# A change to a kernel

A Trainium2 kernel in raw Bass. Each change is traced through the code before it is run; then its result is given, and at the end why.

## The inputs

From the reference program:

~~~python
D_MODEL = 1024
BATCH = 1
SEQ = 512
DEPTH = 1
DEC_BATCH = 1
DEC_SEQ = 32
PAST_LEN = 256
CHUNK = 64
Q_BLOCK = 128
HEAD_DIM = 64
N_HEADS_A = 8
N_HEADS_B = 8
WIDTH_A = N_HEADS_A * HEAD_DIM
WIDTH_B = N_HEADS_B * HEAD_DIM
IDX_HEADS = 8
IDX_DIM = 64
TOPK_MAX = 256
ROPE_THETA = 500000.0
EPS = 1e-6
NEG_INF = -1e30
D_IN = 4 * WIDTH_A + IDX_HEADS * IDX_DIM + IDX_DIM + IDX_HEADS + 4 * WIDTH_B + 2 * D_MODEL
kernel_name = "dsa_stickbreaking_gated_hybrid_step"
_drawn_inputs = setup_inputs
def setup_inputs(seed: int = 0) -> dict:
    key = jax.random.key(seed)
    ks = jax.random.split(key, 16)
    nrm = lambda k, shape, scale: jax.random.normal(k, shape, jnp.float32) * scale
    return {
        "x_prompt": nrm(ks[0], (BATCH, SEQ, D_MODEL), 1.0),
        "x_sample": nrm(ks[1], (DEC_BATCH, DEC_SEQ, D_MODEL), 1.0),
        "cache_a_k": nrm(ks[2], (DEPTH, DEC_BATCH, PAST_LEN, N_HEADS_A, HEAD_DIM), 1.0),
        "cache_a_v": nrm(ks[3], (DEPTH, DEC_BATCH, PAST_LEN, N_HEADS_A, HEAD_DIM), 1.0),
        "cache_idx_k": nrm(ks[4], (DEPTH, DEC_BATCH, PAST_LEN, IDX_DIM), 1.0),
        "cache_b_k": nrm(ks[5], (DEPTH, DEC_BATCH, PAST_LEN, N_HEADS_B, HEAD_DIM), 1.0),
        "cache_b_v": nrm(ks[6], (DEPTH, DEC_BATCH, PAST_LEN, N_HEADS_B, HEAD_DIM), 1.0),
        "norm_g": 1.0 + nrm(ks[7], (DEPTH, D_MODEL), 0.02),
        "w_in": nrm(ks[8], (DEPTH, D_MODEL, D_IN), D_MODEL ** -0.5),
        "q_norm_g": 1.0 + nrm(ks[9], (DEPTH, HEAD_DIM), 0.02),
        "k_norm_g": 1.0 + nrm(ks[10], (DEPTH, HEAD_DIM), 0.02),
        "idx_k_norm_g": 1.0 + nrm(ks[11], (DEPTH, IDX_DIM), 0.02),
        "w_a_out": nrm(ks[12], (DEPTH, WIDTH_A, D_MODEL), WIDTH_A ** -0.5),
        "w_b_out": nrm(ks[13], (DEPTH, WIDTH_B, D_MODEL), WIDTH_B ** -0.5),
        "w_o": nrm(ks[14], (DEPTH, D_MODEL, D_MODEL), D_MODEL ** -0.5),
    }
def setup_inputs(seed=0):
    import zlib
    import numpy as np
    out = dict(_drawn_inputs(seed))
    spreads = {}
    factors = {'cache_b_k': 3.033, 'norm_g': 2.844, 'q_norm_g': 8.0, 'idx_k_norm_g': 2.759}
    for name, (base, spread) in spreads.items():
        noise = np.random.default_rng([zlib.crc32(name.encode()), seed]).standard_normal(out[name].shape)
        drawn = base * np.exp(spread * noise) if base else spread * noise
        out[name] = __import__('jax').numpy.asarray(drawn.astype(out[name].dtype))
    for name, factor in factors.items():
        out[name] = (out[name] * factor).astype(out[name].dtype)
    return out
~~~

## The kernel

This version passes the check below. Parts that the changes do not touch are left out, as marked.

~~~python
from contextlib import ExitStack
import numpy as np
import concourse.bass as bass
from concourse import mybir
F32 = mybir.dt.float32
F32R = mybir.dt.float32r
BF16 = mybir.dt.bfloat16
ALU = mybir.AluOpType
ACT = mybir.ActivationFunctionType
AX = mybir.AxisListType
P = 128
D = 1024
KC = D // P
SEQ, DEC, PAST = 512, 32, 256
NT = SEQ + DEC
HALF_NT = NT // 2
H, HD = 8, 64
PAIRS = H // 2
W = H * HD
EC = W // P
# ... lines 21 to 23 left out
SKEYS = PAST + DEC
KEYS = SEQ + SKEYS
EPS = 1e-6
NEG = -1e30
TAKEN = -3e38
ROT = HD // 4
HR = ROT // 2
UC = 256
XSLOT = [0, 1, 3, 4, 0]
TILES = [(0, P), (P, P), (2 * P, P), (3 * P, P), (SEQ, DEC)]
QA, KA, VA, UA, QI = (W * i for i in range(5))
KI = QI + W
WI = KI + HD
QB = WI + H
KB, VB, UB = QB + W, QB + 2 * W, QB + 3 * W
# ... lines 39 to 44 stand in the diff
UNITS = [("kw", "kw"), ("qi0", "tm"), ("qi1", "tm"), ("vb0", "tm"), ("vb1", "tm"), ("kb0", "tm"),
         ("kb1", "tm"), ("qb0", "fm"), ("qb1", "fm"), ("ka0", "tm"), ("ka1", "tm"), ("qa0", "tm"),
         ("qa1", "tm"), ("va0", "tm"), ("va1", "tm"), ("ua0", "fm"), ("ua1", "fm"), ("ub0", "fm"),
         ("ub1", "fm")]
COL = {"kw": KI, "qi": QI, "vb": VB, "kb": KB, "qb": QB, "ka": KA, "qa": QA, "va": VA, "ua": UA, "ub": UB}
U = {name: i for i, (name, _) in enumerate(UNITS)}
N_PROJ = len(UNITS)
for _d in range(D // P):
    UNITS += [(f"gate{_d}", "gate"), (f"mix{_d}", "mix")]
UNITS += [(f"out{_o}", "out") for _o in range(D // UC)]
GROUPS = []
FIRST_GROUP, LAST_GROUP = {}, {}
for _u in range(N_PROJ):
    _kind = UNITS[_u][1]
    FIRST_GROUP[_u] = len(GROUPS)
    if _kind == "tm":
        GROUPS += [(_u, t) for t in range(5)]
    elif _kind == "kw":
        GROUPS += [(_u, (0, h)) for h in range(2)]
    else:
        GROUPS += [(_u, (f, h)) for f in range(UC // P) for h in range(2)]
    LAST_GROUP[_u] = len(GROUPS) - 1
BANK = []
for _g, (_u, _) in enumerate(GROUPS):
# ... lines 69 to 74 left out
    return sum(32 if UNITS[v][1] in ("gate", "mix") else 16 for v in range(u % 2, u + 1, 2))
# ... lines 76 to 88 left out
A_ITEMS = range(15, 28)
ITEM_BANK = [3 + n - 23 if n >= 23 else n % 6 for n in range(len(ITEMS))]
ITEM_ON_ACT = [n >= 7 and (15 <= n < 23 or n % 2 == 0) for n in range(len(ITEMS))]
def by_act(n):
    return sum(ITEM_ON_ACT[:n])
def by_dve(n):
    return n - by_act(n)
# ... lines 96 to 98 left out
def n_keys(b):
    return SKEYS if b == "s" else P * (b + 1)
def build(nc, x_prompt, x_sample, cache_a_k, cache_a_v, cache_idx_k, cache_b_k, cache_b_v, norm_g, w_in,
# ... lines 102 to 104 left out
    with ExitStack() as ctx:
# ... lines 106 to 120 left out
        vals = sb("vals", 7 * W)[:, :].rearrange("p (t n) -> p t n", t=7)
        at_q = place[0]
        q_flat = sb("q_flat", H * NT)[:, :]
        qT = q_flat[:, 0:H * SEQ].rearrange("p (h n) -> p h n", h=H)
        qS = q_flat[:, H * SEQ:H * NT].rearrange("p (h n) -> p h n", h=H)
        at_k = place[0]
        kT = sb("kT", PAIRS * KEYS)[:, :].rearrange("p (c n) -> p c n", c=PAIRS)
# ... lines 128 to 130 left out
        wk = sb("wk", 5 * PACK)[:, :].rearrange("p (s n) -> p s n", s=5)
        oT = sb("oT", 2 * PAIRS * NT)[:, :].rearrange("p (c n) -> p c n", c=2 * PAIRS)
        bias = sb("bias", PACK)[:, :]
        bias_s = sb("bias_s", SKEYS)[:, :]
        bias_r = sb("bias_r", SKEYS)[:, :]
# ... lines 136 to 138 left out
        ident = sb("ident", P)[:, :]
# ... lines 140 to 155 left out
        mx = sb("mx", 8)[:, :]
        nmx = sb("nmx", 8)[:, :]
        esum = sb("esum", 8)[:, :]
        rsum = sb("rsum", 8)[:, :]
        assert place[0] <= nc.sbuf_usable_end, (place[0], nc.sbuf_usable_end)
        ohi = sb_at("ohi", 2 * PAIRS * NT, F32R, at_v)[:, :].rearrange("p (c n) -> p c n", c=2 * PAIRS)
        olo = sb_at("olo", 2 * PAIRS * NT, F32R, at_v + 8 * PAIRS * NT)[:, :].rearrange("p (c n) -> p c n", c=2 * PAIRS)
        assert at_v + 16 * PAIRS * NT <= at_tm
        res = sb_at("res", 5 * D, F32, at_v)[:, :].rearrange("p (t n) -> p t n", t=5)
        u = tm.rearrange("p t n -> p (t n)")[:, 0:H * NT].rearrange("p (c n) -> p c n", c=H)
        mhi = sb_at("mhi", KC * NT, F32R, at_tm)[:, :].rearrange("p (c n) -> p c n", c=KC)
        mlo = sb_at("mlo", KC * NT, F32R, at_tm + 4 * KC * NT)[:, :].rearrange("p (c n) -> p c n", c=KC)
        iq_flat = sb_at("iq_flat", H * NT, F32R, at_q)[:, :]
        iqT = iq_flat[:, 0:H * SEQ].rearrange("p (h n) -> p h n", h=H)
        iqS = iq_flat[:, H * SEQ:H * NT].rearrange("p (h n) -> p h n", h=H)
# ... lines 171 to 176 stand in the diff
        ps = PS[:, :].rearrange("p (b n) -> p b n", b=8)
        flat = PS[:, :]
        x_in = [sem(f"x_in{t}") for t in range(5)]
        const_in = sem("const_in")
        gx_in = sem("gx_in")
        x_lo_pool = sem("x_lo_pool")
        cache_i_in = sem("cache_i_in")
        cache_bk_in = sem("cache_bk_in")
        cache_bv_in = sem("cache_bv_in")
        cache_ak_in = sem("cache_ak_in")
# ... lines 187 to 190 left out
        w_lo = sem("w_lo")
# ... lines 192 to 201 left out
        group_done = sem("group_done")
        group_out = sem("group_out")
# ... lines 204 to 208 left out
        item_done = sem("item_done")
        item_act = sem("item_act")
        item_hi = sem("item_hi")
        q_zero = sem("q_zero")
        item_dve = sem("item_dve")
# ... lines 214 to 223 left out
        lg_done, mx_done, e_done, p_done, pt_done, pt_out, av_done, av_out = (
            sem(n) for n in ("lg_done", "mx_done", "e_done", "p_done", "pt_done", "pt_out", "av_done", "av_out"))
        u_sig, ou_done, os_done, o_hi, o_lo = (sem(n) for n in ("u_sig", "ou_done", "os_done", "o_hi", "o_lo"))
        gates_done, gates_sig, mix_done, mix_used, mixed, m_hi, m_lo = (
            sem(n) for n in ("gates_done", "gates_sig", "mix_done", "mix_used", "mixed", "m_hi", "m_lo"))
        y_done, y_out = sem("y_done"), sem("y_out")
        st_ki, st_kb, st_vb, st_ka, st_va, st_y = (sem(n) for n in ("st_ki", "st_kb", "st_vb", "st_ka", "st_va", "st_y"))
        act_chain, dve_chain, pool_chain = sem("act_chain"), sem("dve_chain"), sem("pool_chain")
        def u_group(g):
            name, (f, h) = UNITS[GROUPS[g][0]][0], GROUPS[g][1]
            c = (4 if name[1] == "b" else 0) + 2 * int(name[2]) + f
            return u[:, c, HALF_NT * h:HALF_NT * (h + 1)], ps[:, BANK[g], 0:HALF_NT]
        def wview(buf, uu):
            return buf[:, uu % 2, 0:unit_cols(uu)].rearrange(
                "p (c n) -> p c n", c=2 * EC if UNITS[uu][1] == "mix" else KC)
# ... lines 239 to 256 left out
        def _(sp):
            def load_unit(uu):
                if uu >= 2:
                    sp.wait_ge(w_lo, uu - 1)
                name, kind = UNITS[uu]
                dst, ready = wview(raw, uu), raw_ready[uu % 2]
                if kind in ("tm", "fm"):
                    c = COL[name[:2]] + UC * int(name[2])
                    sp.dma_start(dst, wi_v[:, :, c:c + UC]).then_inc(ready, 16)
                elif kind == "kw":
                    sp.dma_start(dst, wi_v[:, :, KI:KI + KW]).then_inc(ready, 16)
                elif kind == "gate":
                    c = P * int(name[4:])
                    sp.dma_start(dst[:, :, 0:P], wi_v[:, :, GA + c:GA + c + P]).then_inc(ready, 16)
                    sp.dma_start(dst[:, :, P:UC], wi_v[:, :, GB + c:GB + c + P]).then_inc(ready, 16)
                elif kind == "mix":
                    c = P * int(name[3:])
                    sp.dma_start(dst[:, 0:EC, :], wa_v[:, :, c:c + P]).then_inc(ready, 16)
                    sp.dma_start(dst[:, EC:2 * EC, :], wb_v[:, :, c:c + P]).then_inc(ready, 16)
                else:
                    c = UC * int(name[3:])
                    sp.dma_start(dst, wo_v[:, :, c:c + UC]).then_inc(ready, 16)
# ... lines 279 to 295 left out
            sp.dma_start(vals[:, 4:6, :], cached(cache_b_v)).then_inc(cache_bv_in, 16)
# ... lines 297 to 302 left out
            sp.wait_ge(group_out, LAST_GROUP[U["vb1"]] + 1)
            sp.wait_ge(sample_rows, sample_units("vb1"))
            sp.dma_start(rows_p(new_b_v_p), vals[:, 0:4, :]).then_inc(st_vb, 16)
            sp.dma_start(rows_s(new_b_v_s), vals[0:DEC, 6, :]).then_inc(st_vb, 16)
            load_unit(U["qb0"])
            load_unit(U["qb1"])
            sp.wait_ge(group_out, LAST_GROUP[U["kb1"]] + 1)
# ... lines 310 to 316 left out
            sp.dma_start(vals[:, 4:6, :], cached(cache_a_v)).then_inc(cache_av_in, 16)
            load_unit(U["ua0"])
            sp.wait_ge(k_rows, 1)
            sp.dma_start(rows_p(new_a_k_p), tm[:, 0:4, W:2 * W]).then_inc(st_ka, 16)
# ... lines 321 to 337 left out
            for g in range(20):
                o, t = divmod(g, 5)
                sp.wait_ge(y_out, g + 1)
                dst, n = (yp[:, t, :], P) if t < 4 else (ys, DEC)
# ... lines 342 to 346 left out
        def _(pe):
            PASSES = ((0, 0), (0, 1), (1, 0))
            xpart, wpart = (xhi, xlo), (whi, wlo)
# ... lines 350 to 360 left out
            def group(g):
                uu, part = GROUPS[g]
                if g == FIRST_GROUP[uu]:
                    pe.wait_ge(w_lo, uu + 1)
                if g == 1:
                    pe.wait_ge(x_lo, 3)
                if group_evacuated_before(g):
                    pe.wait_ge(group_out, group_evacuated_before(g))
                bank = ps[:, BANK[g], :]
                if UNITS[uu][1] == "tm" and part == 4:
                    pe.wait_ge(x_st, 1)
                    for c in range(KC):
                        for b in range(2):
                            mm = pe.matmul(bank[0:2 * DEC, 0:UC], xst[:, c, :], wview(wpart[b], uu)[:, c, :],
                                           start=(c + b == 0), stop=(c + b == KC))
                    mm.then_inc(group_done, 1)
                    return
                k = 0
                for c in range(KC):
                    for a, b in PASSES:
                        w = wview(wpart[b], uu)[:, c, :]
                        if UNITS[uu][1] == "tm":
                            t0, n = TILES[part]
                            out, lhsT, rhs = bank[0:n, 0:UC], xpart[a][:, c, t0:t0 + n], w
                        else:
                            f, h = part
                            m = KW if UNITS[uu][1] == "kw" else P
                            out, lhsT = bank[0:m, 0:HALF_NT], w[:, P * f:P * f + m]
                            rhs = xpart[a][:, c, HALF_NT * h:HALF_NT * (h + 1)]
                        mm = pe.matmul(out, lhsT, rhs, start=(k == 0), stop=(k == 23))
                        k += 1
                mm.then_inc(group_done, 1)
# ... lines 393 to 436 left out
            pe.wait_ge(item_act, by_act(I_ITEMS.stop))
            pe.wait_ge(item_dve, by_dve(I_ITEMS.stop))
            for h in range(H):
                for n in range(len(SCORED) * h, len(SCORED) * (h + 1)):
# ... lines 441 to 443 left out
                    m, q, k0 = (DEC, iqS[:, h, :], SEQ) if b == "s" else (P, iqT[:, h, P * b:P * b + P], 0)
                    for c in range(2):
                        mm = pe.matmul(ps[0:m, n % 6, 0:n_keys(b)], q, ikT[:, c, k0:k0 + n_keys(b)],
                                       start=(c == 0), stop=(c == 1))
                    mm.then_inc(dot_done, 1)
# ... lines 449 to 458 left out
            pe.wait_ge(group_out, LAST_GROUP[U["qb1"]] + 1)
            pe.wait_ge(item_act, by_act(B_ITEMS.stop))
            pe.wait_ge(item_dve, by_dve(B_ITEMS.stop))
            pe.wait_ge(cache_bv_in, 16)
            pe.wait_ge(q_zero, 1)
            def z(s):
# ... lines 465 to 476 left out
                else:
                    for b in range(3):
                        kn = P if b < 2 else DEC
                        for p in range(PAIRS):
                            o = base + 256 * b + 64 * p
                            last = pe.matmul(flat[0:kn, o:o + 64], kT[:, p, SEQ + P * b:SEQ + P * b + kn],
                                             q_flat[:, H * SEQ + 64 * p:H * SEQ + 64 * p + 64],
                                             start=(p == 0 and b != 1), stop=True,
                                             skip_group_check=True)
# ... lines 486 to 490 left out
            def cumulate(s):
                pe.wait_ge(lm_done, s + 1)
                base = 1536 * (s % 2)
                for L in (Lhi, Llo):
# ... lines 495 to 504 left out
                    else:
                        for b in range(3):
                            kn = P if b < 2 else DEC
# ... lines 508 to 516 left out
            def weigh(s, probs, ready, out_ready, done, sample_col):
                pe.wait_ge(ready, s + 1)
                if s % 2 == 0 and s >= 2:
                    pe.wait_ge(out_ready, s // 2)
                if s < H:
                    r = HD * (s % 2)
                    for j in range(4):
                        last = pe.matmul(ps[r:r + HD, 6, P * j:SEQ], vals[:, j, HD * s:HD * s + HD],
                                         probs[:, KOFF[j]:KOFF[j] + SEQ - P * j], start=(j == 0), stop=(j == 3),
                                         skip_group_check=True)
                else:
                    for h in range(H):
                        r = HD * (h % 2)
                        for b in range(3):
                            kn = P if b < 2 else DEC
                            c = sample_col(h, b)
                            last = pe.matmul(ps[r:r + HD, 6, DEC * (h // 2):DEC * (h // 2) + DEC],
                                             vals[0:kn, 4 + b, HD * h:HD * h + HD], probs[0:kn, c:c + DEC],
                                             start=(b == 0), stop=(b == 2), skip_group_check=True)
                last.then_inc(done, 1)
            g = FIRST_GROUP[U["ka0"]]
            for s in range(11):
                for part in range(2):
                    group(g)
# ... lines 541 to 545 left out
                if s >= 2:
                    weigh(s - 2, wk[:, 3 + s % 2, :], a_done, pv_out, pv_done, lambda h, b: 256 * b + DEC * h)
            pe.wait_ge(pv_out, 5)
            for g in range(g, LAST_GROUP[U["va0"]] + 1):
                group(g)
            unit("va1")
            pe.wait_ge(k_rows, 1)
            pe.wait_ge(cache_ak_in, 16)
            for n in A_ITEMS:
                if ITEMS[n] == ("aq", 0):
                    pe.wait_ge(q_rows, 1)
                    pe.wait_ge(group_out, LAST_GROUP[U["va1"]] + 1)
# ... lines 558 to 631 stand in the diff
                pe.wait_ge(w_lo, uu + 1)
                if d >= 1:
                    pe.wait_ge(mix_used, d)
                for br in range(2):
                    for h in range(2):
                        k = 0
                        for c in range(EC):
                            for a, b in PASSES:
                                mm = pe.matmul(ps[:, 4 + 2 * br + h, 0:HALF_NT], wview(wpart[b], uu)[:, EC * br + c, :],
                                               opart[a][:, EC * br + c, HALF_NT * h:HALF_NT * (h + 1)],
                                               start=(k == 0), stop=(k == 11))
                                k += 1
                mm.then_inc(mix_done, 1)
            mpart = (mhi, mlo)
            def out_group(g, chunks):
                o, t = divmod(g, 5)
                uu = N_PROJ + 2 * (D // P) + o
                t0, n = TILES[t]
                for c in chunks:
                    if t < 4:
                        for a, b in PASSES:
                            mm = pe.matmul(ps[0:n, g % 8, 0:UC], mpart[a][:, c, t0:t0 + n], wview(wpart[b], uu)[:, c, :],
                                           start=(c + a + b == 0), stop=(c == KC - 1 and a == 1))
                    else:
                        for b in range(2):
                            mm = pe.matmul(ps[0:2 * DEC, g % 8, 0:UC], xst[:, c, :], wview(wpart[b], uu)[:, c, :],
# ... lines 658 to 661 left out
            pe.wait_ge(w_lo, N_PROJ + 2 * (D // P) + 1)
# ... lines 663 to 665 left out
            for g in range(3):
                out_group(g, [KC - 1]).then_inc(y_done, 1)
            pe.wait_ge(mix_used, D // P)
            pe.wait_ge(m_st, 1)
            for g in range(3, 20):
                o, t = divmod(g, 5)
                if t == 0:
                    pe.wait_ge(w_lo, N_PROJ + 2 * (D // P) + o + 1)
                if g >= 8:
                    pe.wait_ge(y_out, g - 7)
                out_group(g, range(KC)).then_inc(y_done, 1)
        @block.scalar
        def _(act):
            chain = [0]
            def link(ins):
                chain[0] += 1
                ins.then_inc(act_chain, 1)
                act.wait_ge(act_chain, chain[0])
            def w_high(uu):
                act.wait_ge(raw_ready[uu % 2], raw_count(uu))
                if uu >= 2:
                    v = uu - 2
                    if v < N_PROJ:
                        act.wait_ge(group_done, LAST_GROUP[v] + 1)
                    elif UNITS[v][1] == "gate":
                        act.wait_ge(gates_done, (v - N_PROJ) // 2 + 1)
                    elif UNITS[v][1] == "mix":
                        act.wait_ge(mix_done, (v - N_PROJ) // 2 + 1)
                    else:
                        act.wait_ge(y_done, 5 * (v - N_PROJ - 2 * (D // P) + 1))
                n = unit_cols(uu)
                act.activation(whi[:, uu % 2, 0:n], raw[:, uu % 2, 0:n], ACT.Copy).then_inc(w_hi, 1)
            for t, (t0, n) in enumerate(TILES):
# ... lines 699 to 701 left out
                act.activation(wk[0:n, 2, 0:D], tm[0:n, t, :], ACT.Square, accum_out=xss[0:n, t:t + 1]).then_inc(x_sq, 1)
            w_high(0)
            for t, (t0, n) in enumerate(TILES):
                act.wait_ge(x_g, t + 1)
                act.activation(xhi[:, :, t0:t0 + n], wk[:, XSLOT[t], 0:KC * n].rearrange("p (c n) -> p c n", c=KC),
                               ACT.Copy).then_inc(x_hi, 1)
            w_high(1)
            def evacuate(g, high=True):
                uu, part = GROUPS[g]
                name = UNITS[uu][0]
                act.wait_ge(group_done, g + 1)
# ... lines 713 to 724 left out
                else:
                    t, (t0, n) = part, TILES[part]
                    c = UC * int(name[2])
                    if name[0] == "v":
                        dst = vals[0:n, t if t < 4 else 6, c:c + UC]
                    else:
                        c += W if name[:2] == "ka" else 0
                        dst = tm[0:n, t, c:c + UC]
# ... lines 733 to 744 left out
                ins.then_inc(group_out, 1)
# ... lines 746 to 750 left out
            def item(n):
                if not ITEM_ON_ACT[n]:
                    return
                item_out(act, n).then_inc(item_act, 1)
# ... lines 755 to 773 left out
            act.activation(tm[0:DEC, 4, W:W + KW], v[0:DEC, 4, :], ACT.Copy).then_inc(kw_out, 1)
# ... lines 775 to 828 left out
            def weights(s):
# ... lines 830 to 833 left out
                for n, c, w in ([(P, 0, PACK)] if s < H else [(P, 0, 512), (DEC, 512, 256)]):
                    last = act.activation(wk[0:n, 3 + s % 2, c:c + w], flat[0:n, base + c:base + c + w], ACT.Exp)
                last.then_inc(a_done, 1)
            g = FIRST_GROUP[U["ka0"]]
            due = None
            for s in range(11):
                for part in range(2):
                    if not (s < 2 and part):
                        evacuate(g, high=False)
                    if g == LAST_GROUP[GROUPS[g][0]]:
                        due = GROUPS[g][0] + 2
                    g += 1
                    if part == 0 and s < 9:
                        softplus(s)
                    if s == 0 and part == 0:
                        w_high(U["qb1"] + 2)
                if 1 <= s <= 9:
                    weights(s - 1)
                if due is not None:
                    w_high(due)
                    due = None
            evacuate_unit("va0", 2)
# ... lines 856 to 899 stand in the diff
            for k in range(4):
                c = (4, 6, 0, 2)[k]
                act.wait_ge(os_done, k + 1)
                act.activation(ohi[:, c:c + 2, :], oT[:, c:c + 2, :], ACT.Copy).then_inc(o_hi, 1)
            for d in range(D // P):
                act.wait_ge(gates_done, d + 1)
                if d == 0:
                    act.wait_ge(o_lo, 4)
                else:
                    act.wait_ge(mixed, d)
                for f in range(2):
                    last = act.activation(sg[:, f, :].rearrange("p (a n) -> p a n", a=2),
                                          ps[:, 2 * f:2 * f + 2, 0:HALF_NT], ACT.Sigmoid)
                last.then_inc(gates_sig, 1)
                w_high(N_PROJ + 2 * d + 2)
                act.wait_ge(mixed, d + 1)
                act.activation(mhi[:, d, :], sg[:, 2, :], ACT.Copy).then_inc(m_hi, 1)
                w_high(N_PROJ + 2 * d + 3)
            for o in range(D // UC):
# ... lines 919 to 924 left out
                act.activation(low_part[0:DEC, :], ps[DEC:2 * DEC, g % 8, 0:UC], ACT.Copy).then_inc(y_low, 1)
        @block.vector
        def _(dve):
            chain = [0]
            def link(ins):
                chain[0] += 1
                ins.then_inc(dve_chain, 1)
                dve.wait_ge(dve_chain, chain[0])
            def w_low(uu):
                dve.wait_ge(w_hi, uu + 1)
                n = unit_cols(uu)
                dve.tensor_tensor(wlo[:, uu % 2, 0:n], raw[:, uu % 2, 0:n], whi[:, uu % 2, 0:n].bitcast(F32),
                                  ALU.subtract).then_inc(w_lo, 1)
            def x_scale(t):
                t0, n = TILES[t]
                dve.wait_ge(x_rs, t + 1)
                dve.tensor_scalar(tm[0:n, t, :], tm[0:n, t, :], xrs[0:n, t:t + 1], None, ALU.mult).then_inc(x_scaled, 1)
            def x_gain(t):
# ... lines 943 to 947 left out
                dst = wk[:, XSLOT[t], 0:KC * n].rearrange("p (c n) -> p c n", c=KC)
                dve.tensor_tensor(dst, src, gx.unsqueeze(2).to_broadcast([P, KC, n]), ALU.mult).then_inc(x_g, 1)
# ... lines 950 to 998 left out
            dve.wait_ge(group_out, LAST_GROUP[U["qi1"]] + 1)
# ... lines 1000 to 1006 left out
            def item(n):
# ... lines 1008 to 1023 left out
                last.then_inc(item_dve, 1)
            w_low(4)
            for n in I_ITEMS:
# ... lines 1027 to 1041 left out
                last.then_inc(item_dve, 1)
# ... lines 1043 to 1046 left out
            for n, (h, b) in enumerate(DOTS):
# ... lines 1048 to 1050 left out
                if h == 0:
                    dve.tensor_scalar(scores(b), r, w, None, ALU.mult).then_inc(acc_done, 1)
                else:
                    dve.wait_ge(acc_done, n - 3)
                    dve.scalar_tensor_tensor(scores(b), r, w, scores(b), ALU.mult, ALU.add).then_inc(acc_done, 1)
# ... lines 1056 to 1137 left out
            def weighed(s, done, out, c):
                dve.wait_ge(done, s + 1)
                if s < H:
                    dve.tensor_copy(oT[:, c + s // 2, 0:SEQ], ps[:, 6, :]).then_inc(out, 1)
                else:
                    dve.tensor_copy(oT[:, c:c + PAIRS, SEQ:NT],
                                    ps[:, 6, 0:PAIRS * DEC].rearrange("p (c n) -> p c n", c=PAIRS)).then_inc(out, 1)
            g = FIRST_GROUP[U["ka0"]]
            for s in range(11):
                if s < 2:
# ... lines 1148 to 1150 left out
                    dve.wait_ge(group_done, g + 2)
                    dve.tensor_copy(tm[:, t, W:W + UC], ps[:, BANK[g + 1], 0:UC]).then_inc(group_out, 1)
# ... lines 1153 to 1163 left out
                if s == 5:
                    dve.wait_ge(group_out, LAST_GROUP[U["ka1"]] + 1)
# ... lines 1166 to 1176 left out
                for _ in range(2):
                    if g <= LAST_GROUP[U["qa1"]] and g == LAST_GROUP[GROUPS[g][0]]:
                        w_low(GROUPS[g][0] + 2)
                    g += 1
            dve.wait_ge(group_out, LAST_GROUP[U["qa1"]] + 1)
            dve.wait_ge(sample_rows, sample_units("qa1"))
            norm_sums(0, 0, nq_ss)
            norm_sums(0, 1, nq_ss)
            for half in range(2):
                norm_scale(0, half, nq_rs)
                norm_gain(0, half, 0)
            norm_rotate(0, q_rows)
# ... lines 1189 to 1239 stand in the diff
                dve.wait_ge(u_sig, k + 1)
                dve.tensor_tensor(oT[:, c:c + 2, :], oT[:, c:c + 2, :], sgu[:, c:c + 2, :], ALU.mult).then_inc(os_done, 1)
            for k in range(4):
                c = (4, 6, 0, 2)[k]
                dve.wait_ge(o_hi, k + 1)
                dve.tensor_tensor(olo[:, c:c + 2, :], oT[:, c:c + 2, :], ohi[:, c:c + 2, :].bitcast(F32),
                                  ALU.subtract).then_inc(o_lo, 1)
            for d in range(D // P):
                w_low(N_PROJ + 2 * d + 2)
                dve.wait_ge(mix_done, d + 1)
                dve.wait_ge(gates_sig, d + 1)
                for f in range(2):
                    v = sg[:, f, :].rearrange("p (a n) -> p a n", a=2)
                    last = dve.tensor_tensor(v, v, ps[:, 4 + 2 * f:6 + 2 * f, 0:HALF_NT], ALU.mult)
# ... lines 1254 to 1257 left out
                dve.tensor_tensor(sg[:, 2, :], sg[:, 0, :], sg[:, 1, :], ALU.add).then_inc(mixed, 1)
# ... lines 1259 to 1262 left out
            for g in range(20):
# ... lines 1264 to 1267 left out
                ins = dve.tensor_tensor(v, v, ps[0:n, g % 8, 0:UC], ALU.add)
                if t == 4:
                    dve.wait_ge(y_low, o + 1)
                    link(ins)
                    ins = dve.tensor_tensor(v, v, low_part[0:DEC, :], ALU.add)
# ... lines 1273 to 1276 left out
        def _(pool):
            chain = [0]
            def link(ins):
                chain[0] += 1
                ins.then_inc(pool_chain, 1)
                pool.wait_ge(pool_chain, chain[0])
            pool.memset(ident, 0.0).then_inc(const_ready, 1)
# ... lines 1284 to 1287 left out
            pool.affine_select(ident, ident, [[-1, P]], ALU.not_equal, 1.0, base=0, channel_multiplier=1).then_inc(const_ready, 1)
# ... lines 1289 to 1302 left out
            pool.tensor_copy(xst[:, :, DEC:2 * DEC], xlo[:, :, SEQ:NT].bitcast(F32)).then_inc(x_st, 1)
# ... lines 1304 to 1311 left out
            pool.tensor_scalar(gk[:, 0, :], gk[:, 0, :], HD ** -0.5, 0.0, ALU.mult, ALU.add).then_inc(const_ready, 1)
            def add_sample(name):
                pool.wait_ge(group_out, LAST_GROUP[U[name]] + 1)
                c = UC * int(name[2])
                if name[0] == "v":
                    dst = vals[0:DEC, 6, c:c + UC]
                else:
                    c += W if name[:2] == "ka" else 0
                    dst = tm[0:DEC, 4, c:c + UC]
                pool.tensor_tensor(dst, dst, low_part[0:DEC, :], ALU.add).then_inc(sample_rows, 1)
# ... lines 1322 to 1366 left out
            pool.wait_ge(group_out, len(GROUPS))
            pool.wait_ge(pv_out, 5)
            for k in range(4):
                c = (4, 6, 0, 2)[k]
                if k == 2:
                    pool.wait_ge(av_out, 5)
                pool.tensor_tensor(oT[:, c:c + 2, :], oT[:, c:c + 2, :], u[:, c:c + 2, :], ALU.mult).then_inc(ou_done, 1)
            pool.wait_ge(group_done, len(GROUPS))
            pool.wait_ge(m_lo, D // P)
            pool.tensor_copy(xst[:, :, 0:DEC], mhi[:, :, SEQ:NT].bitcast(F32))
            pool.tensor_copy(xst[:, :, DEC:2 * DEC], mlo[:, :, SEQ:NT].bitcast(F32)).then_inc(m_st, 1)
# ... lines 1378 to 1413 left out
~~~

## The check

Each version is built for the chip and then run in the instruction-level simulator with its race detector on. The run must end, and the outputs must be finite and agree with the reference within bounds. A version can fail by a data race, a semaphore race, a deadlock, NaN or inf, wrong values, a read of memory that it has not written, or a refusal by the build. The simulator fills memory that was never written with NaN and refuses most reads of bytes that still belong to an earlier tile. The race detector takes semaphore waits and drains, with what follows from them, as order. Queue order serves between TensorE's matmuls and transposes, except in the row-tile case below; on another engine it does not order a compute instruction's write after an earlier compute instruction's read, whatever the distance. It also counts as data races, when nothing orders them, two engines on one PSUM bank and 32-partition quadrant, reads included; two matmuls from different row tiles of one tiling mode into one bank and quadrant; and two Pool instructions in which different Q7 cores both read or both write the same 16 partitions, the cores being counted from each operand's start partition. A wait on an engine's compute instruction covers its earlier compute instructions. Most reads of SBUF or PSUM bytes last written under another tensor's name are refused, padding included.

## Change 1, to the kernel above

~~~diff
--- before.py
+++ after.py
@@ -39,6 +39,17 @@
 GA = QB + 4 * W
 GB = GA + D
 KW = HD + H
+A_STEPS = [(p, blocks) for p in range(PAIRS) for blocks in ((3,), (2,), (1, 0))]
+N_STEPS = len(A_STEPS) + 1
+A_COL = {3: 0, 2: 0, 1: 0, 0: 256}
+def step_blocks(t):
+    return A_STEPS[t][1] if t < len(A_STEPS) else ("s",)
+def turned_cols(t):
+    return 128 * (step_blocks(t)[0] + 1) if step_blocks(t)[0] != 1 else 384
+def turned_at(blocks, i, j):
+    return P * j if len(blocks) == 1 else {(0, 0): 0, (1, 0): P, (1, 1): 2 * P}[(i, j)]
+def u_groups(t):
+    return [2 * t, 2 * t + 1] if t < 3 else [t + 3] if t < N_STEPS else []
 QOFF = {3: 0, 2: 512, 0: 896, 1: 1024}
 KOFF = {0: 0, 1: 512, 3: 896, 2: 1024}
 PACK = 1280
@@ -171,6 +182,9 @@
         ikT = sb_at("ikT", 2 * KEYS, F32R, at_k)[:, :].rearrange("p (c n) -> p c n", c=2)
         Llo = sb_at("Llo", PACK, F32R, at_wk + 4 * PACK)[:, :]
         Lhi = sb_at("Lhi", PACK, F32R, at_wk + 8 * PACK)[:, :]
+        wk_flat = wk.rearrange("p s n -> p (s n)")
+        prob = wk_flat[:, 0:2048].rearrange("p (d r n) -> p d r n", d=2, r=2)
+        probT = wk_flat[:, 2048:4096].rearrange("p (d r n) -> p d r n", d=2, r=2)
         sg = oT
         sgu = wk.rearrange("p s n -> p (s n)")[:, 0:H * NT].rearrange("p (c n) -> p c n", c=H)
         PS = ctx.enter_context(nc.psum_tensor("PS", [P, 8 * 512], F32))
@@ -558,74 +572,117 @@
                 item(n)
             pe.wait_ge(sample_rows, sample_units("va1"))
             pe.wait_ge(cache_av_in, 16)
-            def logits(s):
-                if s == 0:
+            def logits(t):
+                if t == 0:
                     pe.wait_ge(item_act, by_act(A_ITEMS.stop - PAIRS))
                     pe.wait_ge(item_dve, by_dve(A_ITEMS.stop - PAIRS))
-                if s >= 1:
-                    pe.wait_ge(mx_done, s)
-                if s < H:
-                    for i in (3, 2, 0, 1):
-                        last = pe.matmul(flat[:, QOFF[i]:QOFF[i] + n_keys(i)], qT[:, s, P * i:P * i + P],
-                                         kT[:, s // 2, 0:n_keys(i)], start=True, stop=True, skip_group_check=True)
+                if t == len(A_STEPS):
+                    pe.wait_ge(item_act, by_act(A_ITEMS.stop))
+                    pe.wait_ge(item_dve, by_dve(A_ITEMS.stop))
+                if t >= 2:
+                    pe.wait_ge(mx_done, t - 1)
+                bank = 2 * (t % 2)
+                if t < len(A_STEPS):
+                    p, blocks = A_STEPS[t]
+                    for i in blocks:
+                        w = 192 if i == 2 else min(256, n_keys(i))
+                        for k0 in range(0, n_keys(i), w):
+                            o = A_COL[i] + k0
+                            for r in range(2):
+                                last = pe.matmul(ps[:, bank + r, o:o + w], qT[HD * r:HD * r + HD, 2 * p + r, P * i:P * i + P],
+                                                 kT[HD * r:HD * r + HD, p, k0:k0 + w], start=True, stop=True,
+                                                 skip_group_check=True)
                 else:
                     for p in range(PAIRS):
-                        r = HD * (p % 2)
-                        last = pe.matmul(ps[r:r + HD, p // 2, 0:SKEYS], q_flat[:, H * SEQ + 64 * p:H * SEQ + 64 * p + 64],
-                                         kT[:, p, SEQ:KEYS], start=True, stop=True)
+                        for r in range(2):
+                            last = pe.matmul(ps[DEC * p:DEC * p + DEC, bank + r, 0:SKEYS], qS[HD * r:HD * r + HD, 2 * p + r, :],
+                                             kT[HD * r:HD * r + HD, p, SEQ:KEYS], start=True, stop=True,
+                                             skip_group_check=True)
                 last.then_inc(lg_done, 1)
-            def turn(s):
-                pe.wait_ge(p_done, s + 1)
-                if s >= 1:
-                    pe.wait_ge(pt_out, s)
-                pr = wk[:, s % 2, :]
-                if s < H:
-                    for i in range(4):
-                        for j in range(i + 1):
-                            o = 1536 + KOFF[j] + P * (i - j)
-                            last = pe.transpose(flat[:, o:o + P], pr[:, QOFF[i] + P * j:QOFF[i] + P * j + P], ident)
-                else:
-                    for q in range(2):
+            def turn(t):
+                pe.wait_ge(p_done, t + 1)
+                if t >= 1:
+                    pe.wait_ge(pt_out, t)
+                blocks = step_blocks(t)
+                for r in range(2):
+                    pr = prob[:, t % 2, r, :]
+                    if t < len(A_STEPS):
+                        for i in blocks:
+                            for j in range(i + 1):
+                                o = turned_at(blocks, i, j)
+                                last = pe.transpose(ps[:, 4 + r, o:o + P], pr[:, A_COL[i] + P * j:A_COL[i] + P * j + P], ident)
+                    else:
                         for b in range(3):
                             kn = P if b < 2 else DEC
-                            last = pe.transpose(ps[0:kn, 3 + q, P * b:P * b + P],
-                                                pr[:, 512 * q + P * b:512 * q + P * b + kn], ident)
+                            last = pe.transpose(ps[0:kn, 4 + r, P * b:P * b + P], pr[:, P * b:P * b + kn], ident)
                 last.then_inc(pt_done, 1)
-            g = FIRST_GROUP[U["ua0"]]
-            for s in range(11):
-                if s < 9:
-                    logits(s)
-                if s == 0:
-                    pe.wait_ge(item_act, by_act(A_ITEMS.stop))
-                    pe.wait_ge(item_dve, by_dve(A_ITEMS.stop))
-                if s < H:
-                    group(g)
-                    g += 1
-                if 1 <= s <= 9:
-                    turn(s - 1)
-                if s < H:
-                    group(g)
-                    g += 1
-                if s >= 2:
-                    weigh(s - 2, wk[:, 2 + s % 2, :], pt_out, av_out, av_done,
-                          lambda h, b: 512 * (h // 4) + P * b + DEC * (h % 4))
+            def weigh_pair(t):
+                pe.wait_ge(pt_out, t + 1)
+                if t % 3 == 0 and t >= 3:
+                    pe.wait_ge(av_out, t // 3)
+                pT = probT[:, t % 2]
+                if t < len(A_STEPS):
+                    p, blocks = A_STEPS[t]
+                    for j in range(blocks[0] + 1):
+                        i0 = max(j, blocks[-1])
+                        o = turned_at(blocks, i0, j)
+                        n = P * (blocks[0] + 1 - i0)
+                        for r in range(2):
+                            h = 2 * p + r
+                            last = pe.matmul(ps[HD * r:HD * r + HD, 6, P * i0:P * i0 + n], vals[:, j, HD * h:HD * h + HD],
+                                             pT[:, r, o:o + n], start=(t % 3 == 0 and j == 0), stop=True,
+                                             skip_group_check=True)
+                else:
+                    for p in range(PAIRS):
+                        for b in range(3):
+                            kn = P if b < 2 else DEC
+                            for r in range(2):
+                                h = 2 * p + r
+                                last = pe.matmul(ps[HD * r:HD * r + HD, 6, DEC * p:DEC * p + DEC],
+                                                 vals[0:kn, 4 + b, HD * h:HD * h + HD],
+                                                 pT[0:kn, r, P * b + DEC * p:P * b + DEC * p + DEC],
+                                                 start=(p == 0 and b == 0), stop=True, skip_group_check=True)
+                last.then_inc(av_done, 1)
+            def gates(d, f):
+                uu = N_PROJ + 2 * d
+                for h in range(2):
+                    k = 0
+                    for c in range(KC):
+                        for a, b in PASSES:
+                            mm = pe.matmul(ps[:, 2 * f + h, 0:HALF_NT], wview(wpart[b], uu)[:, c, P * f:P * f + P],
+                                           xpart[a][:, c, HALF_NT * h:HALF_NT * (h + 1)], start=(k == 0), stop=(k == 23))
+                            k += 1
+                if f == 1:
+                    mm.then_inc(gates_done, 1)
+            g0 = FIRST_GROUP[U["ua0"]]
+            for t in range(N_STEPS + 2):
+                if t < N_STEPS:
+                    logits(t)
+                mine = u_groups(t)
+                if mine:
+                    group(g0 + mine[0])
+                if 1 <= t <= N_STEPS:
+                    turn(t - 1)
+                if len(mine) > 1:
+                    group(g0 + mine[1])
+                if t == N_STEPS:
+                    pe.wait_ge(w_lo, N_PROJ + 1)
+                    pe.wait_ge(mx_done, N_STEPS)
+                    gates(0, 0)
+                if t >= 2:
+                    weigh_pair(t - 2)
+            gates(0, 1)
             pe.wait_ge(group_out, len(GROUPS))
             pe.wait_ge(av_out, 5)
+            pe.wait_ge(pt_out, N_STEPS)
             opart = (ohi, olo)
             for d in range(D // P):
                 uu = N_PROJ + 2 * d
-                pe.wait_ge(w_lo, uu + 1)
                 if d >= 1:
+                    pe.wait_ge(w_lo, uu + 1)
                     pe.wait_ge(gates_sig, d)
-                for f in range(2):
-                    for h in range(2):
-                        k = 0
-                        for c in range(KC):
-                            for a, b in PASSES:
-                                mm = pe.matmul(ps[:, 2 * f + h, 0:HALF_NT], wview(wpart[b], uu)[:, c, P * f:P * f + P],
-                                               xpart[a][:, c, HALF_NT * h:HALF_NT * (h + 1)], start=(k == 0), stop=(k == 23))
-                                k += 1
-                mm.then_inc(gates_done, 1)
+                    for f in range(2):
+                        gates(d, f)
                 uu += 1
                 if d == 0:
                     pe.wait_ge(o_lo, 4)
@@ -856,44 +913,51 @@
             evacuate_unit("va1", high=False)
             for n in A_ITEMS:
                 item(n)
-            def exps(s):
-                act.wait_ge(mx_done, s + 1)
-                if s >= 1:
-                    act.wait_ge(p_done, s)
-                pr = wk[:, s % 2, :]
-                parts = [(i, QOFF[i], n_keys(i)) for i in range(4)] if s < H else [(q, 512 * q, SKEYS) for q in range(2)]
-                for i, c, w in parts:
-                    last = act.activation(pr[:, c:c + w], pr[:, c:c + w], ACT.Exp, bias=nmx[:, i:i + 1],
-                                          accum_out=esum[:, i:i + 1])
+            def exps(t):
+                act.wait_ge(mx_done, t + 1)
+                if t >= 2:
+                    act.wait_ge(p_done, t - 1)
+                k = 4 * (t % 2)
+                for r in range(2):
+                    for i in step_blocks(t):
+                        o, n = (0, SKEYS) if i == "s" else (A_COL[i], n_keys(i))
+                        pr = prob[:, t % 2, r, o:o + n]
+                        last = act.activation(pr, pr, ACT.Exp, bias=nmx[:, k:k + 1], accum_out=esum[:, k:k + 1])
+                        k += 1
                 last.then_inc(e_done, 1)
-            def turned(s):
-                act.wait_ge(pt_done, s + 1)
-                if s >= 2:
-                    act.wait_ge(av_done, s - 1)
-                dst = wk[:, 2 + s % 2, :]
-                if s < H:
-                    last = act.activation(dst[:, 0:PACK], flat[:, 1536:1536 + PACK], ACT.Copy)
-                else:
-                    for q in range(2):
-                        act.activation(dst[:, 512 * q:512 * q + 256], ps[:, 3 + q, 0:256], ACT.Copy)
-                        last = act.activation(dst[0:DEC, 512 * q + 256:512 * q + 384], ps[0:DEC, 3 + q, 256:384], ACT.Copy)
+            def turned(t):
+                act.wait_ge(pt_done, t + 1)
+                if t >= 2:
+                    act.wait_ge(av_done, t - 1)
+                dst = probT[:, t % 2]
+                if t < len(A_STEPS):
+                    n = turned_cols(t)
+                    last = act.activation(dst[:, :, 0:n], ps[:, 4:6, 0:n], ACT.Copy)
+                else:
+                    act.activation(dst[:, :, 0:256], ps[:, 4:6, 0:256], ACT.Copy)
+                    last = act.activation(dst[0:DEC, :, 256:384], ps[0:DEC, 4:6, 256:384], ACT.Copy)
                 last.then_inc(pt_out, 1)
-            g = FIRST_GROUP[U["ua0"]]
-            for s in range(11):
-                if s < 9:
-                    exps(s)
-                if s % 2 == 0 and s < 10:
-                    w_high(U["va1"] + 2 + s // 2)
-                if 1 <= s <= 9:
-                    turned(s - 1)
-                if s < H:
-                    if s == 0:
-                        act.wait_ge(st_ka, 32)
-                    u_tile, bank = u_group(g + 1)
-                    act.wait_ge(group_done, g + 2)
-                    act.activation(u_tile, bank, ACT.Copy).then_inc(group_out, 1)
-                    g += 2
-            act.wait_ge(av_done, 9)
+            W_AT = {0: "ua1", 2: "ub0", 5: "ub1", 9: "gate0", 13: "mix0"}
+            unit_of = {name: uu for uu, (name, _) in enumerate(UNITS)}
+            g0 = FIRST_GROUP[U["ua0"]]
+            for t in range(N_STEPS + 1):
+                if t < N_STEPS:
+                    exps(t)
+                if t in W_AT:
+                    w_high(unit_of[W_AT[t]])
+                if t == 0:
+                    act.wait_ge(st_ka, 32)
+                if t == 2:
+                    turned(t - 1)
+                for n in u_groups(t):
+                    if n % 2:
+                        u_tile, bank = u_group(g0 + n)
+                        act.wait_ge(group_done, g0 + n + 1)
+                        act.activation(u_tile, bank, ACT.Copy).then_inc(group_out, 1)
+                if t >= 1 and t != 2:
+                    turned(t - 1)
+            act.wait_ge(av_done, N_STEPS)
+            act.wait_ge(group_out, len(GROUPS))
             for k in range(4):
                 c = (4, 6, 0, 2)[k]
                 act.activation(sgu[:, c:c + 2, :], u[:, c:c + 2, :], ACT.Sigmoid).then_inc(u_sig, 1)
@@ -1189,51 +1253,65 @@
             w_low(U["va0"] + 2)
             for n in A_ITEMS:
                 item(n)
-            def masked(s):
-                dve.wait_ge(lg_done, s + 1)
-                if s >= 2:
-                    dve.wait_ge(pt_done, s - 1)
-                if s >= 1:
-                    dve.wait_ge(e_done, s)
-                if s == H:
+            def masked(t):
+                dve.wait_ge(lg_done, t + 1)
+                if t >= 2:
+                    dve.wait_ge(pt_done, t - 1)
+                if t == len(A_STEPS):
                     dve.wait_ge(bias_rep, 64)
-                pr = wk[:, s % 2, :]
-                if s < H:
-                    parts = [(i, QOFF[i], n_keys(i), bias[:, QOFF[i]:QOFF[i] + n_keys(i)]) for i in range(4)]
-                else:
-                    parts = [(q, 512 * q, SKEYS, bias_r) for q in range(2)]
-                for i, c, w, mask in parts:
-                    last = dve.tensor_tensor_reduce(pr[:, c:c + w], flat[:, c:c + w], mask, 1.0, -3e38,
-                                                    ALU.add, ALU.max, mx[:, i:i + 1])
+                bank, k = 2 * (t % 2), 4 * (t % 2)
+                for r in range(2):
+                    for i in step_blocks(t):
+                        if i == "s":
+                            o, n, mask = 0, SKEYS, bias_r
+                        else:
+                            o, n, mask = A_COL[i], n_keys(i), bias[:, QOFF[i]:QOFF[i] + n_keys(i)]
+                        last = dve.tensor_tensor_reduce(prob[:, t % 2, r, o:o + n], ps[:, bank + r, o:o + n], mask, 1.0, -3e38,
+                                                        ALU.add, ALU.max, mx[:, k:k + 1])
+                        k += 1
                 link(last)
-                k = len(parts)
-                dve.tensor_scalar(nmx[:, 0:k], mx[:, 0:k], -1.0, None, ALU.mult).then_inc(mx_done, 1)
-            def normed(s):
-                dve.wait_ge(e_done, s + 1)
-                pr = wk[:, s % 2, :]
-                parts = [(i, QOFF[i], n_keys(i)) for i in range(4)] if s < H else [(q, 512 * q, SKEYS) for q in range(2)]
-                link(dve.reciprocal(rsum[:, 0:len(parts)], esum[:, 0:len(parts)]))
-                for i, c, w in parts:
-                    last = dve.tensor_scalar(pr[:, c:c + w], pr[:, c:c + w], rsum[:, i:i + 1], None, ALU.mult)
+                k0 = 4 * (t % 2)
+                dve.tensor_scalar(nmx[:, k0:k], mx[:, k0:k], -1.0, None, ALU.mult).then_inc(mx_done, 1)
+            def normed(t):
+                dve.wait_ge(e_done, t + 1)
+                blocks = step_blocks(t)
+                k = 4 * (t % 2)
+                link(dve.reciprocal(rsum[:, k:k + 2 * len(blocks)], esum[:, k:k + 2 * len(blocks)]))
+                for r in range(2):
+                    for i in blocks:
+                        o, n = (0, SKEYS) if i == "s" else (A_COL[i], n_keys(i))
+                        pr = prob[:, t % 2, r, o:o + n]
+                        last = dve.tensor_scalar(pr, pr, rsum[:, k:k + 1], None, ALU.mult)
+                        k += 1
                 last.then_inc(p_done, 1)
-            g = FIRST_GROUP[U["ua0"]]
-            for s in range(11):
-                if s < 9:
-                    masked(s)
-                if s < H:
-                    if s == 0:
-                        dve.wait_ge(st_ka, 32)
-                    u_tile, bank = u_group(g)
-                    dve.wait_ge(group_done, g + 1)
-                    dve.tensor_copy(u_tile, bank).then_inc(group_out, 1)
-                if s < 9:
-                    normed(s)
-                if s % 2 == 0 and s < 10:
-                    w_low(U["va1"] + 2 + s // 2)
-                if s < H:
-                    g += 2
-                if s >= 2 and (s % 2 or s - 2 == H):
-                    weighed(s - 2, av_done, av_out, 0)
+            def weighed_pair(n):
+                if n < PAIRS:
+                    dve.wait_ge(av_done, 3 * n + 3)
+                    dve.tensor_copy(oT[:, n, 0:SEQ], ps[:, 6, :]).then_inc(av_out, 1)
+                else:
+                    dve.wait_ge(av_done, N_STEPS)
+                    dve.tensor_copy(oT[:, 0:PAIRS, SEQ:NT],
+                                    ps[:, 6, 0:PAIRS * DEC].rearrange("p (c n) -> p c n", c=PAIRS)).then_inc(av_out, 1)
+            W_AT = {0: "ua1", 2: "ub0", 5: "ub1", 9: "gate0", 13: "mix0"}
+            unit_of = {name: uu for uu, (name, _) in enumerate(UNITS)}
+            g0 = FIRST_GROUP[U["ua0"]]
+            for t in range(N_STEPS + 2):
+                if t < N_STEPS:
+                    masked(t)
+                if t == 0:
+                    dve.wait_ge(st_ka, 32)
+                for n in u_groups(t):
+                    if n % 2 == 0:
+                        u_tile, bank = u_group(g0 + n)
+                        dve.wait_ge(group_done, g0 + n + 1)
+                        dve.tensor_copy(u_tile, bank).then_inc(group_out, 1)
+                if t < N_STEPS:
+                    normed(t)
+                if t in W_AT:
+                    w_low(unit_of[W_AT[t]])
+                if t in (4, 7, 10, 13):
+                    weighed_pair((t - 4) // 3)
+            weighed_pair(PAIRS)
             for k in range(4):
                 c = (4, 6, 0, 2)[k]
                 dve.wait_ge(ou_done, k + 1)
~~~

### Trace

1. Hunks in order.
- Constants: `A_STEPS` has 4 pairs x 3 = 12 steps, `N_STEPS` = 13; helpers give blocks, columns, and which of the 16 u groups belongs to a step.
- Views: `prob` takes columns 0..2047 of `wk`, `probT` 2048..4095; `wk` has 5 x 1280 = 6400.
- PE: `logits` writes banks 2*(t%2)+r, `turn` banks 4+r, `weigh_pair` bank 6; `gates` is split; the item waits after `logits(0)` move into `logits` at t == 12.
- ACT: `exps`, `turned`, a new loop, `W_AT`.
- DVE: `masked`, `normed`, `weighed_pair`, a new loop with `mx`/`nmx`/`esum`/`rsum` slots at 4*(t%2).

2. Helpers. Pair p has steps 3p (block 3), 3p+1 (block 2), 3p+2 (blocks 1, 0). Block 1 uses columns 0..255 and block 0 256..383. `turned_at` gives 0, 128, 256, and `turned_cols` gives 512, 384, 384. In the last, j=0 has i0=0, n=256, reading columns 0..255 for queries 0 and 1; j=1 reads 256..383. The indices agree.

3. u groups: t=0 gives 0,1; t=1 2,3; t=2 4,5; t=3 gives 6; t=12 gives 15. All 16 appear once. DVE evacuates even n and ACT odd n, matching both loops.

4. Do row tiles collide? In `logits`, r=0 takes partitions 0..63 and r=1 takes 64..127, writing `bank + r`, so the two row tiles always use different banks. At the sample step outputs sit at 32p with the same r-to-bank rule. Each accumulates nothing, so `start=True` clearing a bank's bits costs nothing. This suspicion ends with the operand `ps[:, bank + r, ...]`.

5. Does `weigh_pair` accumulate correctly? At t=0, j=0 the start covers columns 384..511 of bank 6 for each 64-partition half. The Trainium skill's PSUM page says `first_mm` clears bits over the whole bank on the written quadrants, and a later matmul without it overwrites where the bit is clear. Block 2 at columns 256..383 and blocks 1, 0 therefore overwrite first and add after. For t=3 the wait `av_out >= 1` precedes the next start. Sample: start at p=0, b=0 for both halves, the rest the same way.

6. Scalar slots: at most 4 per parity, 8 columns available. `masked(t)` rewrites `mx` and `prob` of t-2 after `pt_done >= t-1`; that follows `p_done` of t-2, hence `e_done` of t-2. `exps(t)` rewrites `esum` after `p_done >= t-1`. `normed(t)` rewrites `rsum` after `e_done >= t+1`, which carries that same `p_done`. Each reuse is ordered by semaphores.

7. Logits banks: t=2 reuses banks 0, 1 after `mx_done >= 1`, and `nmx` of t=0 follows the linked reductions. Middle trip t=7 uses banks 2, 3 after `mx_done >= 6`. `turn(t)` waits `pt_out >= t` before rewriting banks 4, 5, and `turned(t)` waits `av_done >= t-1` before rewriting `probT`. No gap appears.

8. Can the loops lock up? ACT at t=2 runs `turned(1)` before group 5, since PE issues group 4, `turn(1)`, group 5. `w_high(ub0)` at t=2 needs u group 3, issued at t=1; `ub1` at t=5 needs group 7, at t=4; `gate0` at t=9 needs group 11, at t=8; `mix0` at t=13 needs group 15, at t=12. `weighed_pair(0)` at DVE t=4 needs `av_done` 3, from PE t=4, and PE t=5 needs its `av_out`. Every producer is reached earlier.

9. Sample step: `bias_rep >= 64` still guards `bias_r`; four pairs of 32 rows fill all 128 partitions of `prob`, so the transposes read written rows. `turned` leaves rows 32..127 of columns 256..383 alone, and `weigh_pair` reads only `pT[0:kn, ...]` with kn = 32 there.

10. Now the removed waits. Old code after `logits(0)` and before the first `group(g)`: `pe.wait_ge(item_act, by_act(A_ITEMS.stop))` and `pe.wait_ge(item_dve, by_dve(A_ITEMS.stop))`. New code has them only under `if t == len(A_STEPS)`, t=12. At t=0 the waits are for `A_ITEMS.stop - PAIRS` = 24, covering items up to 23. `ITEM_BANK` puts items 24, 25, 26, 27 in banks 4, 5, 6, 7. `ITEM_ON_ACT` is true for 24 and 26 and false for 25 and 27, so DVE reads banks 5 and 7.

11. Which later writes reach those banks? `turn(0)` writes 4 and 5 after `p_done >= 1`; that is DVE's `normed(0)`, queued after its items, and follows `e_done` from ACT's `exps(0)`, after ACT's items. A wait on an engine's compute instruction covers its earlier compute instructions, so banks 4 and 5 are safe. `weigh_pair(0)` in bank 6 comes later still.

12. The u group. The body of `BANK` is left out, but the passing loop fixes it: logits held banks 0..2 (columns 0..1279), turned data 1536..2815 held 3..5, `weigh` held 6, and `group` waits only on group_out for its bank. Only bank 7 remains, and the new layout (0..3, 4..5, 6) leaves 7 as well. So `group(g0)` writes bank 7, where item 27 was put.

13. Does something else order DVE's read of item 27 before `group(g0)`? `group` at the first group of ua0 waits `w_lo >= 16`; DVE issues that `w_low(U["va0"] + 2)` just before `for n in A_ITEMS: item(n)`, so it precedes the read. `group_evacuated_before` counts `group_out`, whose increments up to va1 come from evacuations before the A items (ACT: `evacuate_unit("va1", high=False)`); the next ones follow u groups themselves. `sample_rows` and `cache_av_in` come from Pool and DMA and say nothing of item 27. `item_dve` is waited only to `by_dve(24)`, which excludes 25 and 27. `p_done` is waited at t=1, after both groups of t=0 have begun. Nothing closes it.

14. Effect: at t=0 TensorE runs short logits, then writes bank 7 across all partitions with u group 0 while DVE's copy of item 27 from bank 7 has no order before it. The PSUM page requires guarding by bank and quadrant and says hardware does not arbitrate. The detector counts this regardless of timing.

15. Weighing: new indices, slots, row tiles and the final `gates` (banks 0, 1 after `mx_done >= 13`) hold. The one fault is the lost item wait before the first u group, present on every schedule as an unordered pair. The exact body of `BANK` is unseen, but its value follows from the passing layout. Forecast: a data race on PSUM bank 7.

Verdict before the run: it fails with a data race (chance of passing: 8 in 100).

### Result

The version failed with a data race.

~~~text
PsumBankConflict: PSUM bank conflict (core 0): DVE READ(PS) and the earlier PE WRITE(PS) both use PSUM bank 7, partitions 0-31, and nothing orders them: the earlier instruction is PE instruction #2113 and engine DVE is only synchronized with PE instructions through #2108.
Prior Instruction I-2600 :  PE Matmult wait:S[group_out]>=70 out=[dt.float32@PS_set+3584:[[4096, 128], [1, 272]]] in=[dt.float32r@xhi_49_set:[[4352, 128], [1, 272]], dt.float32r@whi_52_set+2048:[[4096, 128], [1, 128]]] start_tensor_calc=True stop_tensor_calc=False tile_size=(128, 128) tile_position=(0, 0) 
Current Instruction I-6343 : DVE TensorCopy wait:S[item_done]>=28 out=[dt.float32@q_flat_55_set+4096:[[4352, 64], [64, 4], [1, 32]]] in=[dt.float32@PS_set+3584:[[4096, 64], [1, 128]]] 
~~~

## Trying a fix

Steps 10 to 14 found this fault. DVE's TensorCopy waiting `item_done` >= 28 is item 27's read of bank 7; PE #2113 is the u group's Matmult; DVE knows PE only through #2108. The full item waits belong back before `group(g0 + mine[0])`.

~~~diff
--- before.py
+++ after.py
@@ -577,7 +577,4 @@
                     pe.wait_ge(item_act, by_act(A_ITEMS.stop - PAIRS))
                     pe.wait_ge(item_dve, by_dve(A_ITEMS.stop - PAIRS))
-                if t == len(A_STEPS):
-                    pe.wait_ge(item_act, by_act(A_ITEMS.stop))
-                    pe.wait_ge(item_dve, by_dve(A_ITEMS.stop))
                 if t >= 2:
                     pe.wait_ge(mx_done, t - 1)
@@ -659,4 +656,7 @@
                 if t < N_STEPS:
                     logits(t)
+                if t == 0:
+                    pe.wait_ge(item_act, by_act(A_ITEMS.stop))
+                    pe.wait_ge(item_dve, by_dve(A_ITEMS.stop))
                 mine = u_groups(t)
                 if mine:
~~~

Both full item counts now precede the first write to bank 7, and every later `logits` call inherits that order. ACT and DVE finish their item loops before they need `logits(0)` results, and the items' matmuls are already queued, so no new cycle arises. The remaining risk is a second fault hidden by the first, in the new reuse of `wk` or among left-out lines. The other printed handshakes recount cleanly, which makes passing likely. Chance of passing: 87 in 100.

The patched version passed the check.

The run confirms that putting the waits back cures the fault in the simulator; the patched version was not run on a chip. The first write to bank 7 that the try names is the first u group's: TensorE's own write of item 27 into that bank comes before the waits. Bank 7 needs only the `item_dve` part: 27 is odd, so DVE reads it. The `item_act` wait orders more than that bank needs. The patch gives up the change's delay of both waits to step 12, and with it any overlap of the first u group with these copies. No run tested either hunk alone.

## Why change 1 failed

The deciding rule is that two engines on one PSUM bank and quadrant must be ordered. It is in the check and in the Trainium skill's PSUM page, which says that the hardware does not arbitrate, raises `PSUM_COLLISION`, and colliding reads return wrong data. In the passing kernel the two full waits stood between `logits(0)` and the first `group(g)`. A chip is exposed too: item 27 may be overwritten or misread before it reaches `q_flat`.

The trace in hindsight. Steps 10, 12 and 13 decided it: the moved waits, bank 7, and no other order before the first u group. Recounted: `A_ITEMS.stop` is 28, less 4 is 24; ua0 is unit 15, so `w_lo` 16; the u groups over the steps total 16; `mix0` at t = 13 needs group 15, from t = 12. Step 12 inferred bank 7 because the body of `BANK` is left out, and the message confirms it. The other doubts, on row tiles, accumulation, slot reuse and lock-up, rest on the code; the pass of the patched version agrees with them in the simulator only.

To carry over. When a wait that guards PSUM is moved or narrowed to fewer items, list the bank and quadrants of every access it no longer covers, look for the first later access to them by each other engine, in other helpers such as `group` as well, and check whether something else still orders the two.
